# A change to a kernel

A Trainium2 kernel in Tile. Each change is traced through the code before it is run; then its result is given, and at the end why.

## The inputs

From the reference program:

~~~python
D_MODEL = 2048
BATCH = 1
SEQ = 256
DEPTH = 1
LRU_WIDTH = D_MODEL // 2
LRU_HEADS = 8
LRU_BLOCK = LRU_WIDTH // LRU_HEADS
LRU_CONV = 4
LRU_C = 8.0
N_HEADS = 8
N_KV_HEADS = 2
GQA = N_HEADS // N_KV_HEADS
HEAD_DIM = (D_MODEL - LRU_WIDTH) // N_HEADS
ATTN_WIDTH = N_HEADS * HEAD_DIM
KV_WIDTH = N_KV_HEADS * HEAD_DIM
MIX_WIDTH = LRU_WIDTH + ATTN_WIDTH
N_BRANCH = 3
CMP_BLOCK = 32
CMP_STRIDE = 16
SEL_BLOCK = 64
N_SEL = 16
N_LOCAL_SEL = 2
WINDOW = 512
Q_BLOCK = 128
IN_WIDTH = 2 * LRU_WIDTH + ATTN_WIDTH + 6 * KV_WIDTH + N_BRANCH * N_HEADS
D_FF = 3 * D_MODEL
FFN_CONV = 3
EPS = 1e-6
NEG_INF = -1e30
FORCE_SCORE = 1e4
kernel_name = 'hymba_rglru_nsa_convffn_block'
~~~

The reference program's inputs, by name, type and shape:

~~~text
x: float32 [1, 256, 2048]
g_mix: float32 [1, 2048]
w_in: float32 [1, 2048, 4632]
lru_conv_w: float32 [1, 4, 1024]
lru_conv_b: float32 [1, 1024]
lru_wa: float32 [1, 8, 128, 128]
lru_ba: float32 [1, 1024]
lru_wx: float32 [1, 8, 128, 128]
lru_bx: float32 [1, 1024]
lru_lambda: float32 [1, 1024]
cmp_pe_k: float32 [1, 32, 128]
cmp_w1_k: float32 [1, 4096, 128]
cmp_b1_k: float32 [1, 128]
cmp_w2_k: float32 [1, 128, 128]
cmp_pe_v: float32 [1, 32, 128]
cmp_w1_v: float32 [1, 4096, 128]
cmp_b1_v: float32 [1, 128]
cmp_w2_v: float32 [1, 128, 128]
g_lru_out: float32 [1, 1024]
g_attn_out: float32 [1, 1024]
w_out: float32 [1, 2048, 2048]
g_ffn: float32 [1, 2048]
w_up: float32 [1, 2048, 12288]
ffn_conv_w: float32 [1, 3, 6144]
ffn_conv_b: float32 [1, 6144]
w_down: float32 [1, 6144, 2048]
g_final: float32 [2048]
~~~

## The kernel

This version passes the check below.

~~~python
from collections import deque
from contextlib import ExitStack
import concourse.bass as bass
import concourse.tile as tile
from concourse import mybir
from concourse._compat import with_exitstack
from concourse.masks import make_causal_mask, make_identity
F32 = mybir.dt.float32
F32R = mybir.dt.float32r
AF = mybir.ActivationFunctionType
OP = mybir.AluOpType
AX = mybir.AxisListType
P = 128
S = 256
NB = S // P
D = 2048
KT = D // P
LRU = 1024
HEADS = 8
KVH = 2
GQA = HEADS // KVH
FF = 3 * D
NC = 15
CB = 32
CS = 16
EPS = 1e-6
NEG = -1e30
QSCALE = 128 ** -0.5
LOAD = 2048
PART = 1024
LOOK_LOAD = 5
LOOK_SPLIT = 2
FF_CUT = 3
PACE = 655
TAIL = 8
C_X, C_G, C_Q, C_KC, C_VC, C_KS, C_VS, C_KW, C_VW, C_BG = (
    0, 1024, 2048, 3072, 3328, 3584, 3840, 4096, 4352, 4608)
class Part:
    def __init__(self, load, k0, nk, cols, mm, post):
        self.load, self.k0, self.nk, self.cols = load, k0, nk, cols
        self.mm, self.post, self.pre = mm, post, None
        self.hi = self.lo = None
        self.lo_first = False
class Lane:
    def __init__(self):
        self.tasks, self.due = deque(), 0
    def add(self, task):
        self.tasks.append(task)
    def run(self, now):
        while self.tasks and self.due <= now:
            try:
                self.due = max(self.due, now - PACE) + next(self.tasks[0])
            except StopIteration:
                self.tasks.popleft()
    def drain(self):
        for t in self.tasks:
            for _ in t:
                pass
        self.tasks.clear()
@with_exitstack
def hymba_block(ctx, tc, x, g_mix, w_in, lru_conv_w, lru_conv_b, lru_wa, lru_ba, lru_wx, lru_bx, lru_lambda,
                cmp_pe_k, cmp_w1_k, cmp_b1_k, cmp_w2_k, cmp_pe_v, cmp_w1_v, cmp_b1_v, cmp_w2_v,
                g_lru_out, g_attn_out, w_out, g_ffn, w_up, ffn_conv_w, ffn_conv_b, w_down, g_final, out):
    nc = tc.nc
    PSUM = bass.MemoryType.PSUM
    pool = lambda name, bufs=1, **kw: ctx.enter_context(tc.tile_pool(name=name, bufs=bufs, **kw))
    cst = pool("cst")
    resp = pool("res")
    acts = pool("acts", 2 * KT // 4)
    rawp = pool("raw", 3)
    hip = pool("hi", 4)
    lop = pool("lo", 4)
    sm = pool("sm", 2)
    ev = pool("ev", 1)
    ps_mm = pool("ps_mm", 2, space=PSUM)
    ps_s = pool("ps_s", 2, space=PSUM)
    ps_t = pool("ps_t", 2, space=PSUM)
    mm = nc.tensor.matmul
    tt = nc.vector.tensor_tensor
    stt = nc.vector.scalar_tensor_tensor
    ts = nc.vector.tensor_scalar
    act = nc.scalar.activation
    ident = cst.tile([P, P], F32, name="ident")
    make_identity(nc, ident)
    xr = resp.tile([P, NB, D], F32, name="xr")
    x3 = x[0].rearrange("(b p) c -> p b c", p=P)
    def load_x(cg):
        nc.sync.dma_start(xr[:, :, cg * 512:(cg + 1) * 512], x3[:, :, cg * 512:(cg + 1) * 512])
    gm_row = cst.tile([KT, P], F32, name="gm_row")
    load_x(0)
    nc.scalar.dma_start(gm_row, g_mix[0].rearrange("(k p) -> k p", p=P))
    warm = rawp.tile([P, LOAD], F32, name="raw")[:, :256]
    nc.vector.memset(warm, 0.0)
    wps = ps_s.tile([P, 512], F32, name="s")
    for _ in range(4):
        mm(wps[:, :256], lhsT=warm[:, :P], rhs=warm, start=True, stop=True)
    mixctx, cmpctx = ExitStack(), ExitStack()
    mix = mixctx.enter_context(tc.tile_pool(name="mix", bufs=1))
    cmpp = cmpctx.enter_context(tc.tile_pool(name="cmpp", bufs=1))
    rows = cmpp.tile([98, P], F32, name="rows")
    frow = cmpp.tile([96, 2, P], F32, name="frow")
    perow = cmpp.tile([64, P], F32, name="perow")
    r128 = lambda v: v.rearrange("(k p) -> k p", p=P)
    def load_vectors():
        q = nc.gpsimd
        q.dma_start(perow[0:32], cmp_pe_k[0])
        q.dma_start(perow[32:64], cmp_pe_v[0])
        q.dma_start(rows[80:81], cmp_b1_k)
        q.dma_start(rows[81:82], cmp_b1_v)
        q.dma_start(rows[0:32], lru_conv_w[0].rearrange("t (k p) -> (t k) p", p=P))
        for r, v in ((32, lru_conv_b), (40, lru_ba), (48, lru_bx), (56, lru_lambda), (64, g_lru_out), (72, g_attn_out)):
            q.dma_start(rows[r:r + 8], r128(v[0]))
        q.dma_start(rows[82:98], r128(g_ffn[0]))
        q.dma_start(frow[:, 0], ffn_conv_w[0, 0:2].rearrange("t (k p) -> (t k) p", p=P))
        q.dma_start(frow[0:48, 1], r128(ffn_conv_w[0, 2]))
        q.dma_start(frow[48:96, 1], r128(ffn_conv_b[0]))
    load_vectors()
    ones = cst.tile([P, 1], F32, name="ones")
    nc.vector.memset(ones, 1.0)
    cmask = cst.tile([P, P], F32, name="cmask")
    make_causal_mask(nc, cmask, mask_val=NEG)
    cval = cst.tile([P, NB, NC], F32, name="cval")
    cneg = cst.tile([P, NB, NC], F32, name="cneg")
    nc.vector.memset(cval, 1.0)
    for b in range(NB):
        nc.gpsimd.affine_select(cval[:, b], cval[:, b], compare_op=OP.is_ge, fill=0.0, base=b * P - (CB - 1),
                                pattern=[[-CS, NC]], channel_multiplier=1)
    ts(cneg, cval, -1.0, -NEG, op0=OP.add, op1=OP.mult)
    gm = cst.tile([P, KT], F32, name="gm")
    vec = cst.tile([P, 98], F32, name="vec")
    fvec = cst.tile([P, 2, 96], F32, name="fvec")
    pe = cst.tile([P, 64], F32, name="pe")
    cols = lambda dst, src, n: (lambda t: (nc.tensor.transpose(t[:, :n], src, ident[:n, :n]),
                                           nc.vector.tensor_copy(dst, t[:, :n])))(ps_t.tile([P, 512], F32, name="pt"))
    cols(gm, gm_row, KT)
    conv_w = lambda tap, t: vec[:, tap * 8 + t:tap * 8 + t + 1]
    conv_b = lambda t: vec[:, 32 + t:33 + t]
    g_lru = lambda t: vec[:, 64 + t:65 + t]
    g_att = lambda t: vec[:, 72 + t:73 + t]
    g_ff = lambda t: vec[:, 82 + t:83 + t]
    f_w = lambda tap, t: fvec[:, tap // 2, (tap % 2) * 48 + t:(tap % 2) * 48 + t + 1]
    f_b = lambda t: fvec[:, 1, 48 + t:49 + t]
    def inv_sqrt(v, y):
        w = v.shape[-1]
        r = sm.tile([P, w], F32, name="rms_r")
        t = sm.tile([P, w], F32, name="rms_t")
        nc.vector.reciprocal(r, v)
        tc.keep_in_program_order(act(r, r, AF.Sqrt))
        if w == 1:
            stt(t, r, v, r, op0=OP.mult, op1=OP.mult)
        else:
            tt(t, r, r, op=OP.mult)
            tt(t, t, v, op=OP.mult)
        ts(t, t, -0.5, 1.5, op0=OP.mult, op1=OP.add)
        tt(y, r, t, op=OP.mult)
    def inv_rms(total, n, name):
        v = sm.tile(total.shape, F32, name="rms_v")
        y = cst.tile(total.shape, F32, name=name)
        ts(v, total, 1.0 / n, EPS, op0=OP.mult, op1=OP.add)
        inv_sqrt(v, y)
        return y
    def across(rs, name):
        t = ps_t.tile([P, 512], F32, name="pt")
        for b in range(NB):
            mm(t[:, b * P:(b + 1) * P], lhsT=rs[:, b:b + 1].to_broadcast([P, P]), rhs=ident, start=True, stop=True)
        r = cst.tile([P, S], F32, name=name)
        nc.vector.tensor_copy(r, t[:, :S])
        return r
    def over_pair(r):
        return r.unsqueeze(1).to_broadcast([P, 2, S])
    def split_new():
        return acts.tile([P, 4, 2, S], F32R, name="act")
    def scratch_new():
        return split_new().bitcast(F32)
    def two_parts(*jobs):
        for dst, src, gain in jobs:
            act(dst[:, 0], src, AF.Copy, **({} if gain is None else {"scale": gain}))
        for dst, src, gain in jobs:
            hi, lo = dst[:, 0].bitcast(F32), dst[:, 1]
            if gain is None:
                tt(lo, src, hi, op=OP.subtract)
            else:
                stt(lo, src, gain, hi, op0=OP.mult, op1=OP.subtract)
    def transpose_in(cg, g, dst):
        for pair in range(2):
            t = ps_t.tile([P, 512], F32, name="pt")
            for j in range(2):
                c = cg * 512 + (pair * 2 + j) * P
                for b in range(NB):
                    nc.tensor.transpose(t[:, j * S + b * P:j * S + (b + 1) * P], xr[:, b, c:c + P], ident)
            two_parts(*[(dst[:, pair * 2 + j], t[:, j * S:(j + 1) * S], g(cg * 4 + pair * 2 + j)) for j in range(2)])
    junk = cst.tile([P, 512], mybir.dt.bfloat16, name="junk")
    def squares(dst, cg):
        for b in range(NB):
            tc.keep_in_program_order(
                act(junk, xr[:, b, cg * 512:(cg + 1) * 512], AF.Square, accum_out=dst[:, b, cg:cg + 1]))
    parts = []
    lanes = {n: Lane() for n in ("x", "att", "lru", "gate")}
    def group(w, c0, ncols, kts, mm_fn, post, cuts=None, row0=0):
        part_k = PART // ncols
        load_k = LOAD // ncols // part_k * part_k
        cuts = cuts or [min(load_k, kts - k) for k in range(0, kts, load_k)]
        state, mine = {}, []
        for i, n in enumerate(cuts):
            k = sum(cuts[:i])
            src = w[row0 + k * P:row0 + (k + n) * P, c0:c0 + ncols].rearrange("(k p) c -> p k c", p=P)
            ld = {"src": src, "n": n, "cols": ncols, "k0": k, "tile": None, "room": None}
            for j in range(0, n, part_k):
                m = min(part_k, n - j)
                mine.append(Part(ld, k + j, m, ncols, (mm_fn, state, kts), post if k + j + m == kts else None))
        for i, p in enumerate(mine):
            p.lo_first = i > 0 and (len(mine) - 1 - i) % 2 == 0
        parts.extend(mine)
        return mine
    def emit_load(ld):
        size = ld["n"] * ld["cols"]
        room, at = ld["room"] or ({}, 0)
        t = room["t"] if at else rawp.tile([P, LOAD], F32, name="raw")
        room["t"] = t
        ld["tile"] = t[:, at:at + size].rearrange("p (k c) -> p k c", k=ld["n"])
        nc.sync.dma_start(ld["tile"], ld["src"])
    def emit_split(p):
        if p.pre:
            p.pre()
        i = p.k0 - p.load["k0"]
        src = p.load["tile"][:, i:i + p.nk].rearrange("p k c -> p (k c)")
        hi = hip.tile([P, PART], F32R, name="hi")
        lo = lop.tile([P, PART], F32R, name="lo")
        n = p.nk * p.cols
        act(hi[:, :n], src, AF.Copy)
        tt(lo[:, :n], src, hi[:, :n].bitcast(F32), op=OP.subtract)
        p.hi = hi[:, :n].rearrange("p (k c) -> p k c", k=p.nk)
        p.lo = lo[:, :n].rearrange("p (k c) -> p k c", k=p.nk)
    def run_stream():
        il = isp = 0
        now = 0
        for i, p in enumerate(parts):
            while il < len(parts) and il <= i + LOOK_LOAD:
                if parts[il].load["tile"] is None:
                    emit_load(parts[il].load)
                if il in on_load:
                    on_load[il]()
                il += 1
            while isp < len(parts) and isp <= i + (1 if i < 9 else LOOK_SPLIT if i < len(parts) - 9 else 3):
                emit_split(parts[isp])
                isp += 1
            fn, state, kts = p.mm
            for j in range(p.nk):
                fn(p, j, p.k0 + j, state, kts)
                now += PACE * p.cols // 256
                if p.post and j == p.nk - 1:
                    p.post(state)
                for lane in lanes.values():
                    lane.run(now)
    on_load = {}
    def mm_weights_still(src):
        def fn(p, j, k, st, kts):
            if k == 0:
                st["ps"] = ps_mm.tile([P, 2, 512], F32, name="mm")
            tiles = [(i, m) for i in range(p.nk) for m in range(2)]
            order = [(low,) + t for low in ((True, False) if p.lo_first else (False, True)) for t in tiles]
            n = len(order) // p.nk
            for low, i, m in order[j * n:(j + 1) * n]:
                o, kk = st["ps"][:, m], p.k0 + i
                a = src(kk)
                w = (p.lo if low else p.hi)[:, i, m * P:(m + 1) * P]
                if low:
                    mm(o[:, S:], lhsT=w, rhs=a[:, 0], start=False, stop=False)
                else:
                    mm(o, lhsT=w, rhs=a.rearrange("p a s -> p (a s)"), start=kk == 0, stop=kk == kts - 1)
        return fn
    def halves(dst, ps):
        t = ev.tile([P, 2, S], F32, name="ev")
        nc.scalar.copy(t, ps[:, :, S:])
        tt(dst, ps[:, :, :S], t, op=OP.add)
    def scaled_halves(dst, ps, rs):
        halves(dst, ps)
        tt(dst, dst, over_pair(shared[rs]), op=OP.mult)
    def normed(a, rs):
        nc.gpsimd.tensor_tensor(a, a, over_pair(shared[rs]), op=OP.mult)
    def mm_weights_move(src):
        def fn(p, j, k, st, kts):
            if k == 0:
                st["ps"] = ps_mm.tile([P, 2, 512], F32, name="mm")
            for b in range(NB):
                moving(st["ps"][:, b, :p.cols], src(k), b, p, j, k, kts)
        return fn
    def moving(o, a, b, p, j, k, kts, keep=lambda ins: ins):
        h, l = a[:, 0, b * P:(b + 1) * P], a[:, 1, b * P:(b + 1) * P]
        keep(mm(o, lhsT=h, rhs=p.hi[:, j], start=k == 0, stop=False))
        mm(o, lhsT=h, rhs=p.lo[:, j], start=False, stop=False)
        mm(o, lhsT=l, rhs=p.hi[:, j], start=False, stop=k == kts - 1)
    xT = []
    xss = cst.tile([P, NB, 4], F32, name="xss")
    shared = {}
    def ready_x(cg):
        xT.append(split_new())
        transpose_in(cg, lambda k: gm[:, k:k + 1], xT[cg])
    def norm_x():
        for cg in range(4):
            squares(xss, cg)
            yield 2000
        cols(pe, perow, 64)
        cols(vec, rows, 98)
        cols(fvec[:, 0], frow[:, 0], 96)
        cols(fvec[:, 1], frow[:, 1], 96)
        tot = sm.tile([P, NB], F32, name="tot")
        nc.vector.tensor_reduce(tot, xss, axis=AX.X, op=OP.add)
        shared["rs"] = inv_rms(tot, D, "rs")
        yield 3000
        shared["rsb"] = across(shared["rs"], "rsb")
        rsq = cst.tile([P, S], F32, name="rsbq")
        nc.vector.tensor_scalar_mul(rsq, shared["rsb"], QSCALE)
        shared["rsbq"] = rsq
        rsh = cst.tile([P, NB], F32, name="rsh")
        nc.vector.tensor_scalar_mul(rsh, shared["rs"], 0.5)
        shared["rsh"] = rsh
        yield from blocks(0)
        yield from blocks(1)
    tiles_of = lambda src: (lambda k: src[k // 4][:, k % 4])
    still_x, move_x = mm_weights_still(tiles_of(xT)), mm_weights_move(tiles_of(xT))
    kcat = mix.tile([P, KVH, 2, S], F32, name="kcat")
    vnat = [mix.tile([P, NB, 2, 256], F32R, name=f"vnat{i}") for i in range(2)]
    qT = mix.tile([P, HEADS, S], F32, name="qT")
    gates = mix.tile([P, NB, 24], F32, name="gates")
    kcmp = mix.tile([P, KVH * NC], F32, name="kcmp")
    vcmp = [mix.tile([NC, KVH, P], F32R, name=f"vcmp{i}") for i in range(2)]
    kvc = cmpp.tile([P, 2, KVH, S], F32, name="kvc")
    w2 = cmpp.tile([P, 2, P], F32, name="w2")
    kbs = [cmpp.tile([P, CB, 2, KVH * NC], F32R, name=f"kbs{i}") for i in range(2)]
    NST = 4 * KVH * NC
    def post_cmp_in(which):
        def post(st):
            halves(kvc[:, which], st["ps"])
        return post
    def blocks(which):
        tt(kvc[:, which], kvc[:, which], over_pair(shared["rsb"]), op=OP.mult)
        src = kvc[:, which].rearrange("p v (n l) -> p l v n", l=CS)
        yield 700
        kb = cmpp.tile([P, CB, KVH * NC], F32, name="kb")
        dst = kb.rearrange("p l (v n) -> p l v n", v=KVH)
        for half in range(2):
            for v in range(KVH):
                off = pe[:, which * CB + half * CS:which * CB + (half + 1) * CS]
                tt(dst[:, half * CS:(half + 1) * CS, v], src[:, :, v, half:half + NC],
                   off.unsqueeze(2).to_broadcast([P, CS, NC]), op=OP.add)
        yield 700
        act(kbs[which][:, :, 0], kb, AF.Copy)
        tt(kbs[which][:, :, 1], kb, kbs[which][:, :, 0].bitcast(F32), op=OP.subtract)
        yield 700
    def mm_cmp(which):
        def fn(p, j, k, st, kts):
            if k % 2:
                return
            if k == 0:
                st["ps"] = ps_s.tile([P, 512], F32, name="s")
            o = st["ps"][:NST, :2 * P]
            w = kbs[which][:, k:k + 2].rearrange("p l a n -> p (l a n)")
            for m, src in enumerate((p.hi, p.lo)):
                mm(o, lhsT=w, rhs=src[:, j:j + 2].rearrange("p k c -> p (k c)"), start=k == 0 and m == 0,
                   stop=k == kts - 2 and m == 1)
        return fn
    def post_cmp(which):
        n = KVH * NC
        def post(st):
            lanes["x"].add(finish_cmp(st["ps"]))
        def finish_cmp(ps):
            ho = cmpp.tile([NST, 2 * P], F32, name="ho")
            nc.vector.tensor_copy(ho, ps[:NST, :2 * P])
            yield 2000
            t = ps_t.tile([P, 512], F32, name="pt")
            nc.tensor.transpose(t[:, :NST], ho[:, P:], ident[:NST, :NST])
            nc.tensor.transpose(t[:, :NST // 2], ho[:NST // 2, :P], ident[:NST // 2, :NST // 2])
            h = cmpp.tile([P, n], F32, name="h")
            nc.vector.tensor_reduce(h, t[:, :NST].rearrange("p (a n) -> p n a", a=4), axis=AX.X, op=OP.add)
            hT = cmpp.tile([P, n], F32, name="hT")
            act(hT, h, AF.Gelu_apprx_tanh, bias=vec[:, 80 + which:81 + which])
            yield 4000
            t = ps_t.tile([P, 512], F32, name="pt")
            if which == 0:
                mm(t[:, :n], lhsT=w2[:, 0], rhs=hT, start=True, stop=True)
                nc.vector.tensor_copy(kcmp, t[:, :n])
            else:
                for v in range(KVH):
                    o = t[:NC, v * P:(v + 1) * P]
                    mm(o, lhsT=hT[:, v * NC:(v + 1) * NC], rhs=w2[:, 1], start=True, stop=True)
                src = t[:NC, :KVH * P].rearrange("p (v d) -> p v d", v=KVH)
                act(vcmp[0], src, AF.Copy)
                tt(vcmp[1], src, vcmp[0].bitcast(F32), op=OP.subtract)
                cmpctx.close()
                open_mixers()
        return post
    def post_keys(br):
        def post(st):
            scaled_halves(kcat[:, :, br], st["ps"], "rsb")
        return post
    ready = set()
    def post_values(br):
        def post(st):
            ready.add(br)
            for b in range(NB):
                act(vnat[0][:, b, br], st["ps"][:, b, :256], AF.Copy, scale=shared["rs"][:, b:b + 1])
            if br == 1:
                for b in range(NB):
                    act(gates[:, b], st["ps"][:, b, 256:280], AF.Tanh, scale=shared["rsh"][:, b:b + 1])
            for b in range(NB):
                stt(vnat[1][:, b, br], st["ps"][:, b, :256], shared["rs"][:, b:b + 1], vnat[0][:, b, br].bitcast(F32),
                    op0=OP.mult, op1=OP.subtract)
            if br == 1:
                ts(gates, gates, 0.5, 0.5, op0=OP.mult, op1=OP.add)
        return post
    def post_q(i):
        def post(st):
            scaled_halves(qT[:, 2 * i:2 * i + 2], st["ps"], "rsbq")
            if i % 2 == 1:
                yA.append(split_new())
                for b in range(NB):
                    lanes["att"].add(attention(i // 2, b))
        return post
    yA, yL = [], []
    att_sq = cst.tile([P, S], F32, name="att_sq")
    late = {}
    def open_mixers():
        late["at"] = mixctx.enter_context(tc.tile_pool(name="at", bufs=1))
        late["lr"] = mixctx.enter_context(tc.tile_pool(name="lr", bufs=1))
        lam = vec[:, 56:64]
        t = [sm.tile([P, 8], F32, name=f"sp{i}") for i in range(4)]
        sp = cst.tile([P, 8], F32, name="sp")
        stt(t[0], lam, -1.0, lam, op0=OP.mult, op1=OP.max)
        act(t[0], t[0], AF.Exp, scale=-1.0)
        ts(t[1], t[0], 2.0, None, op0=OP.add)
        nc.vector.reciprocal(t[1], t[1])
        tt(t[1], t[0], t[1], op=OP.mult)
        tt(t[2], t[1], t[1], op=OP.mult)
        ts(t[3], t[2], 1.0 / 17, None, op0=OP.mult)
        for n in (15, 13, 11, 9, 7, 5, 3):
            stt(t[3], t[3], 1.0 / n, t[2], op0=OP.add, op1=OP.mult)
        stt(t[3], t[3], 1.0, t[1], op0=OP.add, op1=OP.mult)
        ts(t[0], lam, -1.0, 0.0, op0=OP.mult, op1=OP.max)
        stt(sp, t[3], 2.0, t[0], op0=OP.mult, op1=OP.add)
        late["sp2"] = cst.tile([P, 8], F32, name="sp2")
        late["sp4n"] = cst.tile([P, 8], F32, name="sp4n")
        late["vh"] = cst.tile([P, 16], F32, name="vh")
        nc.vector.tensor_scalar_mul(late["sp2"], sp, 2.0)
        nc.vector.tensor_scalar_mul(late["sp4n"], sp, -4.0)
        nc.vector.tensor_scalar_mul(late["vh"], vec[:, 40:56], 0.5)
    def attention(g, b):
        while "at" not in late:
            yield PACE
        at = late["at"]
        nk = b + 1
        qs = slice(b * P, (b + 1) * P)
        nm = sm.tile([P, GQA, 2], F32, name="nm")
        tot = sm.tile([P, GQA, 3], F32, name="at_tot")
        cf = sm.tile([P, GQA, 3], F32, name="cf")
        c = ps_s.tile([P, 512], F32, name="s")
        c4 = c[:, :GQA * 16].rearrange("p (h n) -> p h n", h=GQA)[:, :, :NC]
        for h in range(GQA):
            mm(c4[:, h], lhsT=qT[:, g * GQA + h, qs], rhs=kcmp[:, g * NC:(g + 1) * NC], start=True, stop=True)
        pc = at.tile([P, GQA, NC], F32, name="pc")
        cm = sm.tile([P, GQA], F32, name="cm")
        tt(pc, c4, cneg[:, b].unsqueeze(1).to_broadcast([P, GQA, NC]), op=OP.add)
        nc.vector.tensor_reduce(cm, pc, axis=AX.X, op=OP.max)
        tt(pc, pc, cm.unsqueeze(2).to_broadcast([P, GQA, NC]), op=OP.subtract)
        act(pc, pc, AF.Exp)
        nc.vector.tensor_reduce(tot[:, :, 0], pc, axis=AX.X, op=OP.add)
        tt(pc, pc, cval[:, b].unsqueeze(1).to_broadcast([P, GQA, NC]), op=OP.mult)
        yield 700
        w = nk * P
        hpb = 2 // nk
        pr = at.tile([P, GQA, 2, S], F32, name="pr")
        for h0 in range(0, GQA, hpb):
            s = ps_s.tile([P, 512], F32, name="s")
            s4 = s.rearrange("p (h r k) -> p h r k", h=hpb, r=2)
            for i in range(hpb):
                mm(s4[:, i], lhsT=qT[:, g * GQA + h0 + i, qs], rhs=kcat[:, g, :, :w], start=True, stop=True)
            diag = s4[:, :, :, w - P:].rearrange("p h r k -> p (h r) k")
            tt(diag, diag, cmask.unsqueeze(1).to_broadcast([P, hpb * 2, P]), op=OP.add)
            nc.vector.tensor_reduce(nm[:, h0:h0 + hpb], s4, axis=AX.X, op=OP.max, negate=True)
            for i in range(hpb):
                for r in range(2):
                    act(pr[:, h0 + i, r, :w], s4[:, i, r], AF.Exp, bias=nm[:, h0 + i, r:r + 1],
                        accum_out=tot[:, h0 + i, r + 1:r + 2])
            yield 1400
        yield 1000
        nc.vector.reciprocal(cf, tot)
        tt(cf, cf, gates[:, b, g * GQA * 3:(g + 1) * GQA * 3].rearrange("p (h r) -> p h r", r=3), op=OP.mult)
        tt(pc, pc, cf[:, :, 0:1].to_broadcast([P, GQA, NC]), op=OP.mult)
        for r in range(2):
            for h in range(GQA):
                (nc.gpsimd.tensor_scalar if r else ts)(pr[:, h, r, :w], pr[:, h, r, :w], cf[:, h, r + 1:r + 2], None, op0=OP.mult)
            yield 1500
        while len(ready) < 2:
            yield PACE
        o = ps_s.tile([P, 512], F32, name="s")
        steps = [(r, k) for r in range(2) for k in range(nk)] + [None]
        before = None
        def weigh(job, first, last):
            kp, p, v = job
            mm(o, lhsT=v[0], rhs=p[0][:kp], start=first, stop=False)
            mm(o, lhsT=v[0], rhs=p[1][:kp], start=False, stop=False)
            mm(o, lhsT=v[1], rhs=p[0][:kp], start=False, stop=last)
        for n, step in enumerate(steps):
            t = ps_t.tile([P, 512], F32, name="pt")
            kp = P if step else NC
            for h in range(GQA):
                src = pr[:, h, step[0], step[1] * P:(step[1] + 1) * P] if step else pc[:, h]
                nc.tensor.transpose(t[:kp, h * P:(h + 1) * P], src, ident)
            pT = [at.tile([P, 512], F32R, name=f"pT{n % 2}{i}") for i in range(2)]
            act(pT[0][:kp], t[:kp], AF.Copy)
            tt(pT[1][:kp], t[:kp], pT[0][:kp].bitcast(F32), op=OP.subtract)
            if before:
                weigh(before, n == 1, False)
            before = kp, pT, [v[:, step[1], step[0], g * P:(g + 1) * P] if step else c[:, g] for v, c in zip(vnat, vcmp)]
            yield 2000
        weigh(before, False, True)
        yield 900
        sq = at.tile([P, 512], F32R, name="pT00").bitcast(F32)
        act(sq, o, AF.Square)
        two_parts(*[(yA[g][:, h, :, qs], o[:, h * P:(h + 1) * P], g_att(g * GQA + h)) for h in range(GQA)])
        nc.gpsimd.tensor_tensor(sq[:, :256], sq[:, :256], sq[:, 256:], op=OP.add)
        nc.gpsimd.tensor_tensor(sq[:, :P], sq[:, :P], sq[:, P:256], op=OP.add)
        if g == 0:
            nc.gpsimd.tensor_copy(att_sq[:, qs], sq[:, :P])
        else:
            nc.gpsimd.tensor_tensor(att_sq[:, qs], att_sq[:, qs], sq[:, :P], op=OP.add)
        yield 1500
        if g == 1 and b == NB - 1:
            yield 5000
            shared["rsA"] = channel_rms(att_sq, "rsA")
    def channel_rms(sq, name):
        t = ps_t.tile([P, 512], F32, name="pt")
        for b in range(NB):
            mm(t[:, b:b + 1], lhsT=sq[:, b * P:(b + 1) * P], rhs=ones, start=True, stop=True)
        tot = sm.tile([P, NB], F32, name="tot")
        nc.vector.tensor_copy(tot, t[:, :NB])
        return inv_rms(tot, LRU, name)
    lru_sq = cst.tile([P, S], F32, name="lru_sq")
    gated = []
    halfway = []
    def post_lru_x(i):
        def post(st):
            xp = late["lr"].tile([P, 2, S + 3], F32, name="xp")
            nc.gpsimd.memset(xp[:, :, 0:3], 0.0)
            scaled_halves(xp[:, :, 3:], st["ps"], "rsb")
            lanes["lru"].add(lru(i, xp))
            if i == 3:
                lanes["lru"].add(recurrence())
        return post
    def lru(i, xp):
        lr = late["lr"]
        if i % 2 == 0:
            halfway.append(scratch_new())
        mine = halfway[i // 2][:, (i % 2) * 2:(i % 2) * 2 + 2]
        q, iu = mine[:, :, 0], mine[:, :, 1]
        u = lr.tile([P, 2, S], F32, name="u")
        u2 = [lr.tile([P, 2, S], F32R, name=f"u{n}") for n in range(2)]
        e = xp[:, :, 3:]
        r = q
        wg2 = [lr.tile([P, 2, 2, P], F32R, name=f"wg{n}") for n in range(2)]
        wg = q.rearrange("p j (h e) -> p j h e", h=2)
        nc.gpsimd.dma_start(wg[:, 0], lru_wa[0, 2 * i:2 * i + 2].rearrange("h p e -> p h e"))
        nc.gpsimd.dma_start(wg[:, 1], lru_wx[0, 2 * i:2 * i + 2].rearrange("h p e -> p h e"))
        act(wg2[0], wg, AF.Copy)
        tt(wg2[1], wg, wg2[0].bitcast(F32), op=OP.subtract)
        for m in range(2):
            t = 2 * i + m
            act(u[:, m], xp[:, m, 0:S], AF.Identity, scale=conv_w(0, t), bias=conv_b(t))
            for tap in range(1, 4):
                stt(u[:, m], xp[:, m, tap:tap + S], conv_w(tap, t), u[:, m], op0=OP.mult, op1=OP.add)
            act(u2[0][:, m], u[:, m], AF.Copy)
            tt(u2[1][:, m], u[:, m], u2[0][:, m].bitcast(F32), op=OP.subtract)
            yield 1500
        yield 700
        for m in range(2):
            t = 2 * i + m
            gp = ps_t.tile([P, 512], F32, name="pt")
            for j in range(2):
                o = gp[:, j * S:(j + 1) * S]
                mm(o, lhsT=wg2[0][:, j, m], rhs=u2[0][:, m], start=True, stop=False)
                mm(o, lhsT=wg2[0][:, j, m], rhs=u2[1][:, m], start=False, stop=False)
                mm(o, lhsT=wg2[1][:, j, m], rhs=u2[0][:, m], start=False, stop=True)
            act(r[:, m], gp[:, :S], AF.Tanh, scale=0.5, bias=late["vh"][:, t:t + 1])
            act(iu[:, m], gp[:, S:], AF.Tanh, scale=0.5, bias=late["vh"][:, 8 + t:9 + t])
            act(e[:, m], r[:, m], AF.Exp, scale=late["sp4n"][:, t:t + 1], bias=late["sp4n"][:, t:t + 1])
            act(r[:, m], r[:, m], AF.Tanh, scale=late["sp2"][:, t:t + 1], bias=late["sp2"][:, t:t + 1])
            yield 1300
        stt(q, e, 1.0, r, op0=OP.add, op1=OP.mult)
        stt(iu, iu, 1.0, u, op0=OP.add, op1=OP.mult)
        yield 1300
    def post_lru_g(i):
        def post(st):
            gt = late["lr"].tile([P, 2, S], F32, name=f"gt{i}")
            scaled_halves(gt, st["ps"], "rsb")
            gated.append(gt)
            if i == 3:
                for n in range(4):
                    lanes["lru"].add(gate(n, gated[n]))
        return post
    def recurrence():
        lr = late["lr"]
        room = [lr.tile([P, 2, S], F32, name="u")]
        room += [lr.tile([P, 2, S], F32R, name=f"u{n}").bitcast(F32) for n in range(2)]
        room.append(lr.tile([P, 2, 2, P], F32R, name="wg0").bitcast(F32).rearrange("p a b e -> p a (b e)"))
        mine = [halfway[i // 2][:, (i % 2) * 2:(i % 2) * 2 + 2] for i in range(4)]
        for m, w in zip(room, mine):
            stt(m, w[:, :, 0], 2.0, w[:, :, 0], op0=OP.subtract, op1=OP.mult)
            act(w[:, :, 0], w[:, :, 0], AF.Identity, scale=-1.0, bias=1.0)
            yield 700
        for m in room:
            act(m, m, AF.Sqrt, scale=-0.25)
        yield 2000
        for m, w in zip(room, mine):
            tt(w[:, :, 1], w[:, :, 1], m, op=OP.mult)
            for j in range(2):
                nc.vector.tensor_tensor_scan(m[:, j], w[:, j, 0], w[:, j, 1], 0.0, op0=OP.mult, op1=OP.add)
            late.setdefault("h", []).append(m)
            yield 1500
    def gate(i, gt):
        act(gt, gt, AF.Gelu_apprx_tanh)
        yield 700
        tt(gt, gt, late["h"][i], op=OP.mult)
        if i % 2 == 0:
            yL.append(split_new())
        two_parts(*[(yL[i // 2][:, (i % 2) * 2 + m], gt[:, m], g_lru(2 * i + m)) for m in range(2)])
        yield 700
        act(gt, gt, AF.Square)
        if i == 0:
            nc.gpsimd.tensor_tensor(lru_sq, gt[:, 0], gt[:, 1], op=OP.add)
        else:
            for m in range(2):
                nc.gpsimd.tensor_tensor(lru_sq, lru_sq, gt[:, m], op=OP.add)
        yield 700
        if i == 3:
            yield 4000
            shared["rsL"] = channel_rms(lru_sq, "rsL")
    hT = []
    hss = cst.tile([P, NB, 4], F32, name="hss")
    def post_out(kind, cg):
        def post(st):
            if cg == 0 and kind == 1:
                for lane in lanes.values():
                    lane.drain()
                mixctx.close()
            sl = slice(cg * 512, (cg + 1) * 512)
            for b in range(NB):
                stt(xr[:, b, sl], st["ps"][:, b], shared["rsL" if kind else "rsA"][:, b:b + 1], xr[:, b, sl], op0=OP.mult, op1=OP.add)
            if kind == 1:
                hT.append(split_new())
                transpose_in(cg, g_ff, hT[cg])
                squares(hss, cg)
                if cg == 3:
                    tot = sm.tile([P, NB], F32, name="tot")
                    nc.vector.tensor_reduce(tot, hss, axis=AX.X, op=OP.add)
                    shared["rsb2"] = across(inv_rms(tot, D, "rs2"), "rsb2")
                    late["ff"] = ctx.enter_context(tc.tile_pool(name="ff", bufs=2))
                    late["gf"] = pool("tail").tile([P, D], F32, name="gf")
                    nc.gpsimd.dma_start(late["gf"], bass.AP(tensor=g_final.tensor, offset=g_final.offset, ap=[[0, P], [1, D]]))
        return post
    FT = FF // P // FF_CUT
    aT = []
    fss = cst.tile([P, NB, 4], F32, name="fss")
    def post_up_u(t0):
        def post(st):
            ff = late["ff"]
            up = ff.tile([P, 2, S + 2], F32, name="up")
            cv = ff.tile([P, 2, S], F32, name="cv")
            nc.gpsimd.memset(up[:, :, 0:2], 0.0)
            halves(up[:, :, 2:], st["ps"])
            normed(up[:, :, 2:], "rsb2")
            for m in range(2):
                t = t0 + m
                ts(cv[:, m], up[:, m, 0:S], f_w(0, t), None, op0=OP.mult)
                stt(cv[:, m], up[:, m, 1:1 + S], f_w(1, t), cv[:, m], op0=OP.mult, op1=OP.add)
                stt(cv[:, m], up[:, m, 2:2 + S], f_w(2, t), cv[:, m], op0=OP.mult, op1=OP.add)
                act(cv[:, m], cv[:, m], AF.Gelu_apprx_tanh, bias=f_b(t))
            normed(cv, "rsb2")
            late["cv"] = cv
        return post
    def post_up_v(t0):
        def post(st):
            cv = late["cv"]
            i = t0 % FT
            if i % 4 == 0:
                aT.append(split_new())
            v = late["ff"].tile([P, 2, S], F32, name="v")
            halves(v, st["ps"])
            tt(v, v, cv, op=OP.mult)
            two_parts((aT[t0 // 4][:, i % 4:i % 4 + 2].rearrange("p k a s -> p a k s"), v, None))
        return post
    def post_down(piece, cg):
        sl = slice(cg * 512, (cg + 1) * 512)
        def post(st):
            tt(xr[:, :, sl], st["ps"], xr[:, :, sl], op=OP.add)
            if piece == FF_CUT - 1:
                squares(fss, cg)
                for b in range(NB):
                    nc.gpsimd.tensor_tensor(xr[:, b, sl], xr[:, b, sl], late["gf"][:, sl], op=OP.mult)
                if cg == 2:
                    nc.vector.tensor_reduce(fpre, fss[:, :, :3], axis=AX.X, op=OP.add)
                    ts(fpre, fpre, 1.0 / D, EPS, op0=OP.mult, op1=OP.add)
                    act(junk[:, 0:1], ones, AF.Sqrt)
        return post
    fpre = cst.tile([P, NB], F32, name="fpre")
    def mm_tail(p, j, k, st, kts):
        if k == 0:
            st["ps"] = [ps_s.tile([P, 512], F32, name="s") for _ in range(NB)]
            st["rest"] = []
        rest = k >= kts - TAIL
        def one(b, p, j, k):
            moving(st["ps"][b], last_act(k), b, p, j, k, kts, tc.keep_in_program_order)
        one(0, p, j, k)
        if rest:
            st["rest"].append((p, j, k))
        else:
            one(1, p, j, k)
        if k == kts - 1:
            finish(0, st)
            for q in st["rest"]:
                one(1, *q)
            finish(1, st)
    def finish(b, st):
        sl = slice(3 * 512, 4 * 512)
        h = xr[:, b, sl]
        v = sm.tile([P, 1], F32, name="fin_v")
        rs = sm.tile([P, 1], F32, name="fin_rs")
        tt(h, st["ps"][b], h, op=OP.add)
        act(junk, h, AF.Square, accum_out=fss[:, b, 3:4])
        ts(v, fss[:, b, 3:4], 1.0 / D, fpre[:, b:b + 1], op0=OP.mult, op1=OP.add)
        inv_sqrt(v, rs)
        o3 = out[0].rearrange("(b p) c -> p b c", p=P)
        act(xr[:, b, 0:512], xr[:, b, 0:512], AF.Copy, scale=rs)
        nc.vector.tensor_scalar_mul(xr[:, b, 512:1024], xr[:, b, 512:1024], rs)
        nc.sync.dma_start(o3[:, b, 0:1024], xr[:, b, 0:1024])
        act(xr[:, b, 1024:1536], xr[:, b, 1024:1536], AF.Copy, scale=rs)
        stt(h, h, rs, late["gf"][:, sl], op0=OP.mult, op1=OP.mult)
        nc.scalar.dma_start(o3[:, b, 1024:], xr[:, b, 1024:])
    wi, wo, wu, wd = w_in[0], w_out[0], w_up[0], w_down[0]
    def by_turns(a, b):
        n = len(parts) - len(a) - len(b)
        parts[n:] = [p for pair in zip(a, b) for p in pair]
        for p, q in zip(parts[n::2], parts[n + 1::2]):
            room = {}
            p.load["room"], q.load["room"] = (room, 0), (room, p.nk * p.cols)
    halves_of = [4] * (KT // 4)
    gk = group(wi, C_KC, 256, KT, still_x, post_cmp_in(0), cuts=[2, 2, 4, 4, 4])
    gv = group(wi, C_VC, 256, KT, still_x, post_cmp_in(1), cuts=halves_of)
    by_turns(gk[1:], gv)
    for cg in range(4):
        gk[cg + (cg > 0)].pre = lambda cg=cg: ready_x(cg)
    group(wi, C_KS, 256, KT, still_x, post_keys(0))
    with_cmp = lambda g, w, which: by_turns(g, group(w[0], 0, P, CB, mm_cmp(which), post_cmp(which), cuts=[8] * (CB // 8)))
    with_cmp(group(wi, C_KW, 256, KT, still_x, post_keys(1), cuts=halves_of), cmp_w1_k, 0)
    still_q = lambda i, cuts=None: group(wi, C_Q + i * 256, 256, KT, still_x, post_q(i), cuts=cuts)
    with_cmp(still_q(0, halves_of), cmp_w1_v, 1)
    group(wi, C_VW, 280, KT, move_x, post_values(1))
    still_q(1)
    group(wi, C_VS, 256, KT, move_x, post_values(0))
    still_q(2)
    still_q(3)
    for i in range(4):
        group(wi, C_X + i * 256, 256, KT, still_x, post_lru_x(i))
        group(wi, C_G + i * 256, 256, KT, still_x, post_lru_g(i))
    for kind, src, row0 in ((0, yA, LRU), (1, yL, 0)):
        for cg in range(4):
            group(wo, cg * 512, 512, LRU // P, mm_weights_move(tiles_of(src)), post_out(kind, cg), row0=row0)
    still_h = mm_weights_still(tiles_of(hT))
    for piece in range(FF_CUT):
        for t0 in range(piece * FT, (piece + 1) * FT, 2):
            group(wu, t0 * P, 256, KT, still_h, post_up_u(t0))
            group(wu, FF + t0 * P, 256, KT, still_h, post_up_v(t0))
        last_act = lambda k, base=piece * FT // 4: aT[base + k // 4][:, k % 4]
        for cg in range(4):
            end = piece == FF_CUT - 1 and cg == 3
            group(wd, cg * 512, 512, FT, mm_tail if end else mm_weights_move(last_act),
                  None if end else post_down(piece, cg), row0=piece * FT * P)
    for cg in range(1, 4):
        on_load[2 * cg] = lambda cg=cg: load_x(cg)
    on_load[0] = lambda: lanes["x"].add(norm_x())
    lanes["x"].due = 6 * 4 * PACE
    w2_load = lambda: [nc.gpsimd.dma_start(w2[:, i], w[0]) for i, w in enumerate((cmp_w2_k, cmp_w2_v))]
    on_load[9] = w2_load
    run_stream()
_INS = ['x', 'g_mix', 'w_in', 'lru_conv_w', 'lru_conv_b', 'lru_wa', 'lru_ba', 'lru_wx', 'lru_bx', 'lru_lambda',
        'cmp_pe_k', 'cmp_w1_k', 'cmp_b1_k', 'cmp_w2_k', 'cmp_pe_v', 'cmp_w1_v', 'cmp_b1_v', 'cmp_w2_v',
        'g_lru_out', 'g_attn_out', 'w_out', 'g_ffn', 'w_up', 'ffn_conv_w', 'ffn_conv_b', 'w_down', 'g_final']
_OUTS = [((1, S, D), 'float32')]
def kernel(**inputs):
    import numpy as _np
    import concourse.bacc as _bacc
    from concourse.bass_utils import run_bass_kernel_spmd as _run
    nc = _bacc.Bacc("TRN2", target_bir_lowering=False, num_devices=1)
    arrays, args = {}, []
    for name in _INS:
        a = _np.ascontiguousarray(inputs[name])
        arrays[f"in_{name}_dram"] = a
        args.append(nc.dram_tensor(f"in_{name}_dram", a.shape, mybir.dt.from_np(a.dtype), kind="ExternalInput").ap())
    for i, (shape, dtype) in enumerate(_OUTS):
        args.append(nc.dram_tensor(f"out_{i}_dram", shape, mybir.dt.from_np(_np.dtype(dtype)), kind="ExternalOutput").ap())
    with tile.TileContext(nc, schedule_with_timeline_sim=True) as tc:
        hymba_block(tc, *args)
    r = _run(nc, [arrays], core_ids=[0])
    return r.results[0]["out_0_dram"]
~~~

## The check

Each version is built for the chip and then run in the instruction-level simulator with its race detector on. The run must end, and the outputs must be finite and agree with the reference within bounds. A version can fail by a data race, a semaphore race, a deadlock, NaN or inf, wrong values, a read of memory that it has not written, or a refusal by the build. The simulator fills memory that was never written with NaN and refuses most reads of bytes that still belong to an earlier tile. Tile gives a tile its slot at its first write; tiles of one tag take their slots in the order in which the code first writes them, while other ready work may be reordered; a deadlock over slots is found when the kernel is built. The race detector takes semaphore waits and drains, with what follows from them, as order. Queue order serves between TensorE's matmuls and transposes, except in the row-tile case below; on another engine it does not order a compute instruction's write after an earlier compute instruction's read, whatever the distance. It also counts as data races, when nothing orders them, two engines on one PSUM bank and 32-partition quadrant, reads included; two matmuls from different row tiles of one tiling mode into one bank and quadrant; and two Pool instructions in which different Q7 cores both read or both write the same 16 partitions, the cores being counted from each operand's start partition. A wait on an engine's compute instruction covers its earlier compute instructions. Most reads of SBUF or PSUM bytes last written under another tensor's name are refused, padding included.

## Change 1, to the kernel above

~~~diff
--- before.py
+++ after.py
@@ -96,6 +96,7 @@
         mm(wps[:, :256], lhsT=warm[:, :P], rhs=warm, start=True, stop=True)
     mixctx, cmpctx = ExitStack(), ExitStack()
     mix = mixctx.enter_context(tc.tile_pool(name="mix", bufs=1))
+    lr = mixctx.enter_context(tc.tile_pool(name="lr", bufs=1))
     cmpp = cmpctx.enter_context(tc.tile_pool(name="cmpp", bufs=1))
     rows = cmpp.tile([98, P], F32, name="rows")
     frow = cmpp.tile([96, 2, P], F32, name="frow")
@@ -195,7 +196,7 @@
             tc.keep_in_program_order(
                 act(junk, xr[:, b, cg * 512:(cg + 1) * 512], AF.Square, accum_out=dst[:, b, cg:cg + 1]))
     parts = []
-    lanes = {n: Lane() for n in ("x", "att", "lru", "gate")}
+    lanes = {n: Lane() for n in ("x", "q", "att", "lru", "gate")}
     def group(w, c0, ncols, kts, mm_fn, post, cuts=None, row0=0):
         part_k = PART // ncols
         load_k = LOAD // ncols // part_k * part_k
@@ -309,13 +310,14 @@
         shared["rs"] = inv_rms(tot, D, "rs")
         yield 3000
         shared["rsb"] = across(shared["rs"], "rsb")
-        rsq = cst.tile([P, S], F32, name="rsbq")
-        nc.vector.tensor_scalar_mul(rsq, shared["rsb"], QSCALE)
-        shared["rsbq"] = rsq
         rsh = cst.tile([P, NB], F32, name="rsh")
         nc.vector.tensor_scalar_mul(rsh, shared["rs"], 0.5)
         shared["rsh"] = rsh
+        rsqt = cst.tile([P, NB], F32, name="rsqt")
+        nc.vector.tensor_scalar_mul(rsqt, shared["rs"], QSCALE)
+        shared["rsq"] = rsqt
         yield from blocks(0)
+        decay_scales()
         yield from blocks(1)
     tiles_of = lambda src: (lambda k: src[k // 4][:, k % 4])
     still_x, move_x = mm_weights_still(tiles_of(xT)), mm_weights_move(tiles_of(xT))
@@ -327,7 +329,7 @@
     vcmp = [mix.tile([NC, KVH, P], F32R, name=f"vcmp{i}") for i in range(2)]
     kvc = cmpp.tile([P, 2, KVH, S], F32, name="kvc")
     w2 = cmpp.tile([P, 2, P], F32, name="w2")
-    kbs = [cmpp.tile([P, CB, 2, KVH * NC], F32R, name=f"kbs{i}") for i in range(2)]
+    kbs = []
     NST = 4 * KVH * NC
     def post_cmp_in(which):
         def post(st):
@@ -345,6 +347,8 @@
                 tt(dst[:, half * CS:(half + 1) * CS, v], src[:, :, v, half:half + NC],
                    off.unsqueeze(2).to_broadcast([P, CS, NC]), op=OP.add)
         yield 700
+        kbs.append(split_new().rearrange("p k a s -> p (k a s)")[:, :CB * 2 * KVH * NC]
+                   .rearrange("p (l a n) -> p l a n", l=CB, a=2))
         act(kbs[which][:, :, 0], kb, AF.Copy)
         tt(kbs[which][:, :, 1], kb, kbs[which][:, :, 0].bitcast(F32), op=OP.subtract)
         yield 700
@@ -388,12 +392,24 @@
                 act(vcmp[0], src, AF.Copy)
                 tt(vcmp[1], src, vcmp[0].bitcast(F32), op=OP.subtract)
                 cmpctx.close()
-                open_mixers()
+                late["at"] = mixctx.enter_context(tc.tile_pool(name="at", bufs=1))
         return post
     def post_keys(br):
         def post(st):
             scaled_halves(kcat[:, :, br], st["ps"], "rsb")
         return post
+    def by_token(st, rs):
+        tok = lr.tile([P, NB, 512], F32, name="tok")
+        for b in range(NB):
+            act(tok[:, b], st["ps"][:, b], AF.Copy, scale=shared[rs][:, b:b + 1])
+        return tok
+    def turned(tok, pair):
+        t = ps_t.tile([P, 512], F32, name="pt")
+        for j in range(2):
+            c = (pair * 2 + j) * P
+            for b in range(NB):
+                nc.tensor.transpose(t[:, j * S + b * P:j * S + (b + 1) * P], tok[:, b, c:c + P], ident)
+        return t.rearrange("p (j s) -> p j s", j=2)
     ready = set()
     def post_values(br):
         def post(st):
@@ -409,20 +425,22 @@
             if br == 1:
                 ts(gates, gates, 0.5, 0.5, op0=OP.mult, op1=OP.add)
         return post
-    def post_q(i):
-        def post(st):
-            scaled_halves(qT[:, 2 * i:2 * i + 2], st["ps"], "rsbq")
-            if i % 2 == 1:
-                yA.append(split_new())
-                for b in range(NB):
-                    lanes["att"].add(attention(i // 2, b))
-        return post
+    def post_q(g):
+        def post(st):
+            lanes["q"].add(queries(g, by_token(st, "rsq")))
+        return post
+    def queries(g, tok):
+        for pair in range(2):
+            yield 1300
+            h = g * GQA + pair * 2
+            act(qT[:, h:h + 2], turned(tok, pair), AF.Copy)
+        yA.append(split_new())
+        for b in range(NB):
+            lanes["att"].add(attention(g, b))
     yA, yL = [], []
     att_sq = cst.tile([P, S], F32, name="att_sq")
     late = {}
-    def open_mixers():
-        late["at"] = mixctx.enter_context(tc.tile_pool(name="at", bufs=1))
-        late["lr"] = mixctx.enter_context(tc.tile_pool(name="lr", bufs=1))
+    def decay_scales():
         lam = vec[:, 56:64]
         t = [sm.tile([P, 8], F32, name=f"sp{i}") for i in range(4)]
         sp = cst.tile([P, 8], F32, name="sp")
@@ -536,19 +554,23 @@
         nc.vector.tensor_copy(tot, t[:, :NB])
         return inv_rms(tot, LRU, name)
     lru_sq = cst.tile([P, S], F32, name="lru_sq")
-    gated = []
+    scanned = []
     halfway = []
-    def post_lru_x(i):
-        def post(st):
-            xp = late["lr"].tile([P, 2, S + 3], F32, name="xp")
-            nc.gpsimd.memset(xp[:, :, 0:3], 0.0)
-            scaled_halves(xp[:, :, 3:], st["ps"], "rsb")
-            lanes["lru"].add(lru(i, xp))
-            if i == 3:
+    def post_lru_x(cg):
+        def post(st):
+            tok = by_token(st, "rs")
+            for pair in range(2):
+                lanes["lru"].add(lru(2 * cg + pair, tok, pair))
+            if cg == 1:
                 lanes["lru"].add(recurrence())
         return post
-    def lru(i, xp):
-        lr = late["lr"]
+    def lru(i, tok, pair):
+        while "vh" not in late:
+            yield PACE
+        yield 1300
+        xp = lr.tile([P, 2, S + 3], F32, name="xp")
+        nc.gpsimd.memset(xp[:, :, 0:3], 0.0)
+        act(xp[:, :, 3:], turned(tok, pair), AF.Copy)
         if i % 2 == 0:
             halfway.append(scratch_new())
         mine = halfway[i // 2][:, (i % 2) * 2:(i % 2) * 2 + 2]
@@ -588,17 +610,11 @@
         stt(q, e, 1.0, r, op0=OP.add, op1=OP.mult)
         stt(iu, iu, 1.0, u, op0=OP.add, op1=OP.mult)
         yield 1300
-    def post_lru_g(i):
-        def post(st):
-            gt = late["lr"].tile([P, 2, S], F32, name=f"gt{i}")
-            scaled_halves(gt, st["ps"], "rsb")
-            gated.append(gt)
-            if i == 3:
-                for n in range(4):
-                    lanes["lru"].add(gate(n, gated[n]))
+    def post_lru_g(cg):
+        def post(st):
+            lanes["gate"].add(gate(cg, by_token(st, "rs")))
         return post
     def recurrence():
-        lr = late["lr"]
         room = [lr.tile([P, 2, S], F32, name="u")]
         room += [lr.tile([P, 2, S], F32R, name=f"u{n}").bitcast(F32) for n in range(2)]
         room.append(lr.tile([P, 2, 2, P], F32R, name="wg0").bitcast(F32).rearrange("p a b e -> p a (b e)"))
@@ -614,38 +630,46 @@
             tt(w[:, :, 1], w[:, :, 1], m, op=OP.mult)
             for j in range(2):
                 nc.vector.tensor_tensor_scan(m[:, j], w[:, j, 0], w[:, j, 1], 0.0, op0=OP.mult, op1=OP.add)
-            late.setdefault("h", []).append(m)
+            scanned.append(m)
             yield 1500
-    def gate(i, gt):
-        act(gt, gt, AF.Gelu_apprx_tanh)
+    def gate(cg, tok):
+        while len(scanned) < 4:
+            yield PACE
+        yield 1300
+        turns = [turned(tok, pair) for pair in range(2)]
+        gts = [lr.tile([P, 2, S], F32, name=f"gt{pair}") for pair in range(2)]
+        for gt, t in zip(gts, turns):
+            act(gt, t, AF.Gelu_apprx_tanh)
         yield 700
-        tt(gt, gt, late["h"][i], op=OP.mult)
-        if i % 2 == 0:
-            yL.append(split_new())
-        two_parts(*[(yL[i // 2][:, (i % 2) * 2 + m], gt[:, m], g_lru(2 * i + m)) for m in range(2)])
-        yield 700
-        act(gt, gt, AF.Square)
-        if i == 0:
-            nc.gpsimd.tensor_tensor(lru_sq, gt[:, 0], gt[:, 1], op=OP.add)
-        else:
-            for m in range(2):
-                nc.gpsimd.tensor_tensor(lru_sq, lru_sq, gt[:, m], op=OP.add)
-        yield 700
-        if i == 3:
-            yield 4000
+        yL.append(split_new())
+        for pair, gt in enumerate(gts):
+            i = 2 * cg + pair
+            tt(gt, gt, scanned[i], op=OP.mult)
+            two_parts(*[(yL[cg][:, pair * 2 + m], gt[:, m], g_lru(2 * i + m)) for m in range(2)])
+            yield 700
+        for pair, gt in enumerate(gts):
+            act(gt, gt, AF.Square)
+            if cg == 0 and pair == 0:
+                nc.gpsimd.tensor_tensor(lru_sq, gt[:, 0], gt[:, 1], op=OP.add)
+            else:
+                for m in range(2):
+                    nc.gpsimd.tensor_tensor(lru_sq, lru_sq, gt[:, m], op=OP.add)
+            yield 700
+        if cg == 1:
+            yield 1300
             shared["rsL"] = channel_rms(lru_sq, "rsL")
     hT = []
     hss = cst.tile([P, NB, 4], F32, name="hss")
     def post_out(kind, cg):
         def post(st):
-            if cg == 0 and kind == 1:
+            if cg == 0 and kind == 0:
                 for lane in lanes.values():
                     lane.drain()
                 mixctx.close()
             sl = slice(cg * 512, (cg + 1) * 512)
             for b in range(NB):
                 stt(xr[:, b, sl], st["ps"][:, b], shared["rsL" if kind else "rsA"][:, b:b + 1], xr[:, b, sl], op0=OP.mult, op1=OP.add)
-            if kind == 1:
+            if kind == 0:
                 hT.append(split_new())
                 transpose_in(cg, g_ff, hT[cg])
                 squares(hss, cg)
@@ -748,20 +772,19 @@
     by_turns(gk[1:], gv)
     for cg in range(4):
         gk[cg + (cg > 0)].pre = lambda cg=cg: ready_x(cg)
-    group(wi, C_KS, 256, KT, still_x, post_keys(0))
     with_cmp = lambda g, w, which: by_turns(g, group(w[0], 0, P, CB, mm_cmp(which), post_cmp(which), cuts=[8] * (CB // 8)))
-    with_cmp(group(wi, C_KW, 256, KT, still_x, post_keys(1), cuts=halves_of), cmp_w1_k, 0)
-    still_q = lambda i, cuts=None: group(wi, C_Q + i * 256, 256, KT, still_x, post_q(i), cuts=cuts)
-    with_cmp(still_q(0, halves_of), cmp_w1_v, 1)
+    wide = lambda c0, post: group(wi, c0, 512, KT, move_x, post)
+    for cg in range(2):
+        wide(C_X + cg * 512, post_lru_x(cg))
+    with_cmp(group(wi, C_KS, 256, KT, still_x, post_keys(0), cuts=halves_of), cmp_w1_k, 0)
+    with_cmp(group(wi, C_KW, 256, KT, still_x, post_keys(1), cuts=halves_of), cmp_w1_v, 1)
+    wide(C_Q, post_q(0))
     group(wi, C_VW, 280, KT, move_x, post_values(1))
-    still_q(1)
     group(wi, C_VS, 256, KT, move_x, post_values(0))
-    still_q(2)
-    still_q(3)
-    for i in range(4):
-        group(wi, C_X + i * 256, 256, KT, still_x, post_lru_x(i))
-        group(wi, C_G + i * 256, 256, KT, still_x, post_lru_g(i))
-    for kind, src, row0 in ((0, yA, LRU), (1, yL, 0)):
+    wide(C_Q + 512, post_q(1))
+    for cg in range(2):
+        wide(C_G + cg * 512, post_lru_g(cg))
+    for kind, src, row0 in ((1, yL, 0), (0, yA, LRU)):
         for cg in range(4):
             group(wo, cg * 512, 512, LRU // P, mm_weights_move(tiles_of(src)), post_out(kind, cg), row0=row0)
     still_h = mm_weights_still(tiles_of(hT))
~~~

### Trace

1. Diff inventory.
 - Pool `lr` opens between `mix` and `cmpp`.
 - A lane "q" is added.
 - `norm_x` drops `rsbq`, adds `rsqt` [P,2] and calls `decay_scales()` between the two `blocks`.
 - `kbs` becomes a list of views of tag "act".
 - `at` opens where `open_mixers` ran.
 - New `by_token` (tag `tok`, [P,2,512]) and `turned` (tag `pt`, one bank).
 - `post_q`/`queries`, `post_lru_x`/`lru` and `post_lru_g`/`gate` move to 512-column groups. `late["h"]` becomes `scanned`, and tags gt0..gt3 become gt0, gt1.
 - In `post_out` the drain, pool close and hT work move to kind 0.
 - The group order changes, and kind 1 runs before kind 0.

2. Does SBUF still fit? Bytes per partition, padded to 32:
 - res 16384, acts 65536, raw 24576, hi and lo 32768, ev 2048: 141312.
 - mix: 4096+8192+8192+192+128+2048 = 22848.
 - lr: tok 4096, xp 2080, u 2048, u0/u1 4096, wg0/wg1 4096, gt0/gt1 4096 = 20512. The old lr, with four gt and no tok, was also 20512.
 - cmpp without kbs: 512+1024+512+4096+1024+3840+1024+128+128 = 12288.
 - cst about 8928, sm about 1024.
 - Early total 206912. Late total, with `at` (256+8192+8192 = 16640) replacing cmpp, is 211264. The usable size is about 224-16 = 208 KiB. The late phase is 992 below the passing kernel's (rsbq -1024, rsqt +32), so both fit.

3. Pool nesting. The stack is mix, lr, cmpp. `cmpctx.close()` pops cmpp, then `at` goes on top. `mixctx.close()` pops at, lr, mix before `ff` opens at kind 0, cg 3. The order is last-in first-out.

4. Is `kbs[which]` filled before `mm_cmp` indexes it? `now` is 20960 after the 32 KC/KV steps. The X groups then step 1310 each. `norm_x` starts at 15720. Its squares fall at 15720, 18340, 20305 and 22270, `rs` at 24890, `rsb` at 27510, kbs0 at 30130, `decay_scales` at 31440 and kbs1 at 34060. `mm_cmp(0)` starts after 62880. View size: 32*2*30 = 1920 of 2048 elements. The unwritten 128 are never read, and `kbs[which][:, k:k+2]` flattens to 120 contiguous columns, equal to NST.

5. Is `shared["rs"]` there for `post_lru_x(0)`? That post comes at 41920 and `rs` at 24890. `shared["rsq"]` is set at 27510. `late["vh"]` is guarded by `while "vh" not in late`, and it exists by 31440.

6. `tok` has one slot; can a new first write precede an older tok's last read in the code? tok1 is written at 41920. lru(0) takes chunks at 43230, 44540, 45850, 47160, 48470, 49780, 51090; lru(1) reads `turned(tok, 1)` at about 52400. tok2 comes at 62880. lru(3) reads it near 74000, and tok3 (Q0) comes at 62880+2*20944+20960 = 125728. `queries(0)` reads by about 129000; tok4 is at 168624. tok5 is at 189584 and tok6 at 210544, each read within about 2620 of being written. No read trails the next write, so there is no slot cycle.

7. PSUM. ps_mm holds 2*2 banks, ps_s 2, ps_t 2: eight. A wide group writes `st["ps"][:, b, :512]`, one bank per b, with `start=k == 0` in each. The PSUM page limits a matmul to 512 fp32 in one bank, which is met exactly. `gate` holds both `pt` slots with `turns`, but the two GELUs reading them follow immediately and need only gt0/gt1. No third pt sits between, so nothing is held in a circle.

8. Layout and operand rules. `turned` puts channel (pair*2+j)*128 of token block b at column j*S+b*P, which gives [P,2,S]. X group cg, pair gives tiles 4cg+2pair+j = 2i+j. Q gives head g*4+2pair+j. Scaling by `rs` per token partition equals the former `rsb` per column. The [P,1] scale in `AF.Copy` is legal on ScalarE, which can read PSUM. No Pool instruction touches PSUM; the Pool memset is on SBUF xp. xp columns 0:3 and 3:259 are both written before tap 3 reads up to 259.

9. Acts tag, 8 slots, by first write: xT0-3, kbs0, kbs1, halfway0 (43230), halfway1. Next come yA0 (about 158000), yL0 (about 192000), yA1 (about 203000) and yL1 (213164). The kbs slots free after 83824 and 104768, and the halfway slots after `recurrence` near 93000. Those four releases serve the four y tiles. hT0-3 come after the last xT reader, G1. hT and aT then follow the old pattern.

10. Is yL[1] written before kind 1 reads it? Let N = 210544. `gate(1)` chunks: wait at N, turn and GELU at N+1310, `yL.append` and pair 0 at N+2620, pair 1 at N+3930. The k=4 matmul is traced after N+5240, so all halves of yL[1] precede their readers.

11. Is `shared["rsL"]` set before `post_out(1, 0)`? Squares fall at N+5240 and N+6550, and the `yield 1300` is reached at N+7860, giving due = N+7205+1300 = N+8505. `channel_rms` therefore runs at N+9170, after k=6. The post is called at k=7 with now = N+10480. This closes by one step, and the pace is fixed Python arithmetic, so it cannot slip.

12. The drain no longer precedes kind 1. Does anything for kind 0 lag? Attention(0,0) resumes when `ready` is full at 147664. With 1310-steps its tail ends near 158000, (0,1) near 184400, (1,0) near 202700, (1,1) near 228900, and rsA near 234200. Kind 0 matmuls start at 210544+32*1310 = 252464 and the first post is later still. Both yA tiles and rsA are complete.

13. Tags u, u0, u1, wg0: `recurrence` runs after lru(3) in the same lane, and `scanned` keeps them unreused until `gate`. gt0/gt1 of gate(1) come after gate(0)'s squares, in one lane. `lru_sq` is initialised at cg 0, pair 0.

14. Output side. yL pairs with row0 0 and yA with LRU. xr gets the LRU term for all four cg before kind 0 adds attention, transposes to hT and squares, so hT sees the full residual. `rsb2` is made at kind 0, cg 3, before any `normed`.

15. Weighing. No step ends in a fault. The riskiest new access is `shared["rsL"]` in `post_out(1, 0)`, closed by the one `yield 1300` that puts `channel_rms` at N+9170 before N+10480. Next is the late SBUF total, closed by being smaller than the passing kernel's. The forecast is that the version passes.

Verdict before the run: it passes the check (chance of passing: 88 in 100).

### Result

The version read memory that it had not written, or went out of bounds.

~~~text
RuntimeError: Attempt to read data for sbuf tensor gates_157 (id: 27) accessed memory that's uninitialized
~~~

## Trying a fix

The message names `gates_157`: `gates` was read before it held data. Its only writer is `post_values(1)`, the post of the `C_VW` group. Formerly `post_q(1)`, which added `attention(0, 0)`, came after that group. Change 1 puts `wide(C_Q, post_q(0))` before it. Q0 posts at 125728 and VW steps 716, so `queries(0)` adds `attention(0, 0)` at 127876. Its yields run at 128592, 130024 and 131456, so the multiply by `gates[:, b, ...]` is emitted at 132172. `post_values(1)` comes only at 125728 + 16*716 = 137184. `while len(ready) < 2` stands below that read and guards only `vnat`. The repair must hold the read until 1 is in `ready`. A wait there keeps the new group order, which moving `C_VW` would alter.

~~~diff
--- before.py
+++ after.py
@@ -502,4 +502,6 @@
             yield 1400
         yield 1000
+        while 1 not in ready:
+            yield PACE
         nc.vector.reciprocal(cf, tot)
         tt(cf, cf, gates[:, b, g * GQA * 3:(g + 1) * GQA * 3].rearrange("p (h r) -> p h r", r=3), op=OP.mult)
~~~

All of `post_values(1)` is emitted before the lanes run again, so the `gates` read now follows its writes. Resuming at 137184, `attention(0, 0)` still reaches the `vnat` wait before 147664, so later attention times and the `rsA` estimate stay put. No tile or byte is added, and no PSUM tile awaits its reader across the wait. `kcmp` and `vcmp` are already covered by the `at` guard. A race hidden by the early stop is the remaining risk. Chance of passing: 88 in 100.

The patched version passed the check.

The run confirms that the added wait closes the `gates` read; the patched version was not run on a chip. It is a cure: the read now follows its writes, and the group order of change 1 is kept. Of the steps that `attention(0, 0)` no longer emits during `C_VW`, only the `reciprocal` could rightly have come that early; the product into `cf` and the scaling of `pc` and `pr` by it need `gates`. Tracing `C_VW` before `wide(C_Q, post_q(0))` would be another place to mend it.

## Why change 1 failed

Dependencies follow the traced order, so a read that the code emits before the first write of its tile never waits for that write. Before the change, attention tasks were queued only at `i % 2 == 1`, after `C_VW`, and that order alone protected the read. `ready.add(br)` opens `post_values`, but no yield separates it from the writes. A chip would be harmed too: stale SBUF bytes would weight group 0, block 0.

The trace in hindsight. Step 12 fell short: "Attention(0,0) resumes when `ready` is full at 147664". It looked at the task only from the `vnat` wait onward. The stretch above that wait was taken as safe without listing its inputs. Step 1 noted that "The group order changes", and no step asked who writes `gates` before its first read.

The printed code showed it: walking the yields 700, 1400, 1400 and 1000 in 716-unit steps puts the read 5012 units before the post.

Step 15's "No step ends in a fault" and its choice of `shared["rsL"]` as the riskiest access fall with this. The SBUF totals of step 2 add up as stated, and the patched version, which adds no tile, was built and passed.

To carry over. When weight groups are reordered around tasks that run interleaved with them, list every tensor the task reads and, unless a guard above the read already waits for its writes, compare the step of that read with the post that writes it. Here the `at` guard at the head of `attention` stood above the read of `gates` but did not wait for its writes. A wait further down the task protects only what follows it.
